# Transformer encoder layer with mixed attention, memory attention and routed experts

A Trainium2 kernel in Tile, and a series of changes to it. Each change is traced through the code, then its result is given.

The kernel normalizes the input, runs several attention and recurrent mixers and a memory attention, then routes each token to experts and adds the normalized residual. Expert weights are cut into twelve chunks a pair of experts, and `ering`, which has grown to 22 one-buffer slots before the pair loop, hands each chunk the next slot; `expert_ahead(pr + 1)` loads one pair ahead through `nc.sync`. `pair(pr)` runs two expert FFNs on the tensor engine, with the scalar and vector engines moving PSUM results into `pk` and `yhl`, and `combine` adds them into the `acc` banks. Pairs 1, 3 and 5 take two more ring slots in `gather_parts` for the high and low parts of `u`, from which the rows of the next four experts are gathered. Tile orders reads and writes of a tile, and the pair loop stands under `tc.manual_schedule()`.

## The inputs

The reference program's inputs, by name, type and shape:

~~~text
x: float32 [1, 256, 1024]
mem: float32 [1, 256, 1024]
ln_in_g: float32 [1024]
ln_in_b: float32 [1024]
w_in: float32 [1, 1024, 3588]
fox_fb: float32 [1, 4]
lam_q1: float32 [1, 32]
lam_k1: float32 [1, 32]
lam_q2: float32 [1, 32]
lam_k2: float32 [1, 32]
diff_norm_g: float32 [1, 64]
hgrn_lb: float32 [1, 512]
hgrn_norm_g: float32 [1, 128]
w_out: float32 [1, 1024, 1024]
mem_wq: float32 [1, 1024, 1024]
mem_wk: float32 [1, 1024, 1024]
mem_wv: float32 [1, 1024, 1024]
mem_wo: float32 [1, 1024, 1024]
router_w: float32 [1024, 16]
router_b: float32 [16]
w1: float32 [1, 16, 1024, 512]
w3: float32 [1, 16, 1024, 512]
w2: float32 [1, 16, 512, 1024]
ln_g: float32 [1, 3, 1024]
ln_b: float32 [1, 3, 1024]
~~~

## The kernel

This version passes the check below. Parts that the changes do not touch are left out, as marked.

~~~python
import math
from contextlib import ExitStack
import concourse.bass as bass
import concourse.tile as tile
from concourse import mybir
from concourse.masks import make_identity
from concourse._compat import with_exitstack
F32 = mybir.dt.float32
F32R = mybir.dt.float32r
BF = mybir.dt.bfloat16
I32 = mybir.dt.int32
AF = mybir.ActivationFunctionType
OP = mybir.AluOpType
AX = mybir.AxisListType
PSUM = bass.MemoryType.PSUM
P = 128
T = 256
D = 1024
KT = 8
NE = 16
FF = 512
CAP = 64
ALPHA = 2.0 ** 0.25
IALPHA = 1.0 / ALPHA
EPS = 1e-5
LAM_INIT = 0.2
NEG = -1e30
SLOT = 8 * 260
VECTOR = "K8 PT00 PT10 Q64 dT0 dy3 fk mq2"
SCALAR = "hi0 mv1"
WARM0 = 5
XO = 0
YL = 0
YM = 1
YR = 9
YH = 2
YD = 2
YS = 0
YB = 0
YF = 1
YK = 2
CHAINS = "dhfr"
POOL = "X2 fP0 pv2 wl.mo0.1 wl.mo2.1 wl.mo3.1 wl.mq2.0 wl.mq2.1"
# ... lines 44 to 52 left out
):
    nc = tc.nc
    V, S, G, TE = nc.vector, nc.scalar, nc.gpsimd, nc.tensor
    def tap(name, ap):
        if dbg is not None and name in dbg:
            nc.sync.dma_start(dbg[name], ap)
# ... lines 59 to 64 left out
    const = ctx.enter_context(tc.tile_pool(name="const", bufs=1))
    small = ctx.enter_context(tc.tile_pool(name="small", bufs=3))
    keep = ctx.enter_context(tc.tile_pool(name="keep", bufs=1))
    ringa = ctx.enter_context(tc.tile_pool(name="ringa", bufs=1))
    ps_ctx = ExitStack()
    pp_ = ps_ctx.enter_context(tc.tile_pool(name="pp", bufs=1, space=PSUM))
    pools = [None]
    ws = ctx.enter_context(tc.tile_pool(name="ws", bufs=1))
    xa = ctx.enter_context(tc.tile_pool(name="xa", bufs=1))
    mix_ctx = ExitStack()
    mix = mix_ctx.enter_context(tc.tile_pool(name="mix", bufs=1, side="right"))
    NA, NB_ = 3, 8
    cnt = [0]
    class Ring:
        def __init__(self, slots):
            self.slots, self.pos = slots, 0
        def next(self, n=SLOT, dt=F32):
            pool, tag, bufs = self.slots[self.pos % len(self.slots)]
            self.pos += 1
            cnt[0] += 1
            return pool.tile([P, n], dt, tag=tag, name=f"w_{cnt[0]}", bufs=bufs)
    class Slots:
        def __init__(self, pool, tag, n, shape, dt=F32):
            self.pool, self.shape, self.dt = pool, shape, dt
            self.free = [f"{tag}{i}" for i in range(n)]
            self.held = {}
        def get(self, name):
# ... lines 92 to 95 left out
            t = self.pool.tile(self.shape, self.dt, tag=tag, name=f"{name}_{cnt[0]}", bufs=1)
# ... lines 97 to 104 left out
        def put(self, t):
            self.free.append(self.held.pop(id(t))[0])
# ... lines 107 to 112 left out
    def t8(tag, dt=F32):
        cnt[0] += 1
        return xa.tile([P, KT, T], dt, tag=f"t8{tag}", name=f"t8{tag}_{cnt[0]}", bufs=1)
    def sm(shape, name, dt=F32, bufs=3):
        cnt[0] += 1
        return small.tile(shape, dt, tag=f"sm_{'_'.join(map(str, shape))}_{dt}", name=f"{name}_{cnt[0]}", bufs=bufs)
    def ps1(name):
        cnt[0] += 1
        n_ps[0] += 1
        return pools[0].tile([P, 512], F32, tag=f"p{(n_ps[0] - 1) % 4}", name=f"{name}_{cnt[0]}", bufs=1)
    xz = keep.tile([P, 2, D], F32, tag="xz", name="xz")
# ... lines 124 to 139 left out
    ident = const.tile([P, P], F32, tag="ident", name="ident")
    make_identity(nc, ident)
    epsc = const.tile([P, 2], F32, tag="epsc", name="epsc")
    G.memset(epsc[:, 0:1], EPS)
    G.memset(epsc[:, 1:2], EPS * IALPHA * IALPHA)
    gb0 = ws.tile([P, 2, D], F32, tag="act", name="gb0", bufs=1)
# ... lines 146 to 148 left out
    def load_gb(ln, t):
        gb = t.rearrange("p (a d) -> p a d", a=2)
        for i, a in enumerate((ln_g, ln_b)):
            nc.sync.dma_start(gb[:, i, :], a[0, ln:ln + 1, :].to_broadcast([P, D]))
        return gb
# ... lines 154 to 194 left out
    def do_split(full, a):
        hi, lo = a
        S.copy(hi, full)
        V.tensor_sub(lo, full, hi.bitcast(F32))
    def cols(kt):
        return slice(256 * (kt // 2) + kt % 2, 256 * (kt // 2) + 256, 2)
# ... lines 201 to 221 left out
    def split_w(j, half, which=(0, 1)):
        t, n = j.w
        if half == 0 and 0 in which:
            cnt[0] += 1
            i = jobs.index(j) % 2
            j.ws = tuple(ws.tile([P, SLOT], F32R, tag=f"{tag}{i}", name=f"{tag}_{cnt[0]}", bufs=1) for tag in ("wh", "wl"))
# ... lines 228 to 232 left out
    def parts(j):
        return tuple(a[:, :KT * j.n].rearrange("p (k n) -> p k n", k=KT) for a in j.ws)
    def proj_a(o, w, cb, a):
# ... lines 236 to 241 left out
        for kt in range(KT):
            TE.matmul(o, wl[:, kt, c], ah[:, kt, :], start=False, stop=(kt == KT - 1))
    def proj_b(o, w, tb, a, part=range(KT), first=True, last=True):
        wh, wl = w
        ah, al = a
# ... lines 247 to 252 left out
    PLACE = {}
    for eng, names in ((V, VECTOR), (S, SCALAR), (G, POOL)):
        PLACE.update((n, eng) for n in names.split())
    def on(name, usual):
        return PLACE.get(name, usual)
    def copy(name, usual, dst, src):
        eng = on(name, usual)
        (eng.copy if eng is S else eng.tensor_copy)(dst, src)
    LOGEXP, SILU = "natural_log_exp_and_others", "silu_and_others"
    def preload(name):
        S.preload_act_table_set(name)
    class Halves:
        def __init__(self, lo, hi):
            self.t = lo, hi
        def __getitem__(self, i):
            p, k, c = i
            if isinstance(k, int):
                return self.t[k // 4][p, k % 4, c]
            return self.t[k.start // 4][p, slice(k.start % 4, k.stop - k.start // 4 * 4), c]
    def act(dt=F32R):
        cnt[0] += 1
        return ws.tile([P, KT, T], dt, tag="act", name=f"act_{cnt[0]}", bufs=1)
    def act4(dt=F32R):
        cnt[0] += 1
        return ws.tile([P, 4, T], dt, tag="act4", name=f"act4_{cnt[0]}", bufs=2)
    def act_pair():
        return act(), Halves(act4(), act4())
    class Job:
        def __init__(self, name, src, c0, n, half, after=None):
            self.name, self.src, self.c0, self.n, self.half, self.after = name, src, c0, n, half, after
    WAIT = "wait"
    jobs, done, active = [], set(), []
    n_load, n_first, n_split, n_run = [0], [0], [0], [0]
    AHEAD = NA
    def loads_ahead(n):
        while n_load[0] < min(n, len(jobs)):
            j = jobs[n_load[0]]
            j.w = load_w(j.src, j.c0, j.n, parts=2 if n_load[0] == 0 else 1)
            n_load[0] += 1
    def first_ahead(n):
        while n_first[0] < min(n, 2 * len(jobs)):
            split_w(jobs[n_first[0] // 2], n_first[0] % 2, (0,))
            n_first[0] += 1
    def splits_ahead(n):
        while n_split[0] < min(n, 2 * len(jobs)):
            first_ahead(n_split[0] + 1)
            split_w(jobs[n_split[0] // 2], n_split[0] % 2, (1,))
            n_split[0] += 1
    def start(*gens):
        active.extend(gens)
    def tick():
        todo = list(active)
        while todo:
# ... lines 306 to 318 left out
            todo = blocked if moved else []
    def run_half(half, beside=tick, first=False):
        i = n_run[0]
        j = jobs[i]
# ... lines 323 to 333 left out
    def run(n=1, extra=None, first=False):
        for _ in range(n):
            for half in range(2):
                run_half(half, first=first)
            if extra:
                extra()
    def drain():
        while active:
            tick()
    def begin(g):
        next(g)
        start(g)
    def finish(g):
        for _ in g:
            pass
    def until(*names):
        while not all(n in done for n in names):
            yield WAIT
    def rows2(t):
        return t.rearrange("p k t -> p (k t)").rearrange("p (b c) -> p b c", b=2)
    def job_a(name, src, c0, a, evac):
        def half(j, cb):
            if cb == 0:
                j.ps = bj.get(name)
            proj_a(j.ps[:, cb * T:(cb + 1) * T], parts(j), cb, a)
        def after(j):
            evac(j.ps.rearrange("p (a t) -> p a t", a=2))
            bj.put(j.ps)
        jobs.append(Job(name, src, c0, 256, half, after))
    def job_b(name, src, c0, a, evac):
        def half(j, tb):
            if tb == 0:
                j.ps = bj.get(name)
            proj_b(j.ps[:, tb * 256:(tb + 1) * 256], parts(j), tb, a)
        def after(j):
            evac(j.ps.rearrange("p (a t) -> p a t", a=2))
            bj.put(j.ps)
        jobs.append(Job(name, src, c0, 256, half, after))
    def to(name, eng, dst):
        return lambda ps: copy(name, eng, dst, ps)
    def silu(dst, src):
        S.activation(dst, src, AF.Silu)
# ... lines 376 to 378 left out
    hc = mix.tile([P, 4, T], F32, tag="hc", name="hc")
    hck = mix.tile([P, 4, T], F32, tag="hck", name="hck")
    fq = mix.tile([P, 2, T], F32, tag="fq", name="fq")
    fk = mix.tile([P, 2, T], F32, tag="fk", name="fk")
    fv = mix.tile([P, 2, 256], F32, tag="fv", name="fv")
    dq = mix.tile([P, 2, T], F32, tag="dq", name="dq")
    dk = mix.tile([P, 2, T], F32, tag="dk", name="dk")
    dv = mix.tile([P, 2, 256], F32, tag="dv", name="dv")
    lf = mix.tile([P, 2, 4, 32], F32, tag="lf", name="lf")
# ... lines 388 to 390 left out
    def hq(): return hold["hq"]
    def hk(): return hold["hk"]
    def hv(): return rows2(hold["hvg"][:, 0:4, :])
    def hgs(): return rows2(hold["hvg"][:, 4:8, :])
    def bc(ap, n):
        return ap.to_broadcast(list(ap.shape[:-1]) + [n])
# ... lines 397 to 417 left out
        def half(j, cb):
            if cb == 0:
                j.ps = b1.get("hf")
            proj_a(j.ps[:, cb * T:(cb + 1) * T], parts(j), cb, hT)
        def after(j):
            if i == 0:
                preload(LOGEXP)
            start(hf_chain(i, j.ps))
# ... lines 426 to 434 left out
        def out(j, tb):
            V.tensor_add(j.fl[:, tb, :], j.ps[:, 256:260], fb)
            copy("fv", V, fv[:, tb, :], j.ps[:, :256])
            bj.put(j.ps)
# ... lines 439 to 447 left out
    def job_hi(i):
        job_b(f"hi{i}", w_in, 2564 + 256 * i, hT,
              lambda ps: copy(f"hi{i}", V, hv()[:, :, 256 * i:256 * i + 256], ps))
    def job_hg(i):
        def half(j, tb):
            if tb == 0:
                j.ps = bj.get("hg")
            proj_b(j.ps[:, tb * 256:(tb + 1) * 256], parts(j), tb, hT)
# ... lines 456 to 468 left out
    def job_hq(i):
        job_a(f"hq{i}", w_in, 1540 + 256 * i, hT, lambda ps: silu(hq()[:, 2 * i:2 * i + 2, :], ps))
    def job_mv(i):
        def evac(ps):
            if "mv" not in hold:
                hold["mv"] = keep.tile([P, 2, D], F32, tag="h", name="mv")
            copy(f"mv{i}", V, hold["mv"][:, :, 256 * i:256 * i + 256], ps)
        job_b(f"mv{i}", mem_wv, 256 * i, memT, evac)
    def job_mk(i):
        job_a(f"mk{i}", mem_wk, 256 * i, memT, to(f"mk{i}", S, kT[:, 2 * i:2 * i + 2, :]))
    def q_parts(hd):
        return [hold["qT"][:, 4 * (hd % 2) + 2 * n:4 * (hd % 2) + 2 * n + 2, :] for n in range(2)]
    def job_mq(i):
        def evac(ps):
            if "qT" not in hold:
                hold["qT"] = t8("B", F32R)
            do_split(ps, q_parts(i))
        job_a(f"mq{i}", mem_wq, 256 * i, h1T, evac)
    sts = {}
    def res_mm(ln, j, i, tb, a):
        proj_b(j.ps[:, :256], parts(j), tb, a)
    def res_out(ln, j, i, tb, ps=None):
        c = slice(256 * i, 256 * i + 256)
        if (ln, tb) not in sts:
            sts[ln, tb] = const.tile([P, 4, 6], F32, tag=f"st{tb}", name=f"st{ln}{tb}")
# ... lines 494 to 503 left out
        def after(j):
            res_out(ln, j, i, 1)
            bj.put(j.ps)
        jobs.append(Job(f"z{ln}{i}", wsrc, 256 * i, 256, half, after))
    yTs, h1T, at = [], [], []
    ORDER = ("mk0 mk1 mk2 hq0 hq1 hf0 hf1 dv dq dk fv fk hi0 fq hg0 hg1 hi1 mk3 mv0 wo0 wo1 wo2 wo3 mv1 mv2 mv3 mq0 mq1 mq2 mq3 mo0 mo1 mo2 mo3").split()
# ... lines 510 to 526 left out
    early = const.tile([P, 2 * KT * NE], F32, tag="early", name="early")
    rw = early[:, :KT * NE].rearrange("p (k e) -> p k e", k=KT)
    rb = const.tile([P, NE], F32, tag="rb", name="rb")
    bw = const.tile([P, NE], F32, tag="bw", name="bw")
    gbr = mix.tile([P, 2, KT], F32, tag="gbr", name="gbr")
    gbc = const.tile([P, 2, KT], F32, tag="gbc", name="gbc")
    fb = mix.tile([P, 4], F32, tag="fb", name="fb")
    vc = mix.tile([P, 2], F32, tag="vc", name="vc")
    lamv = mix.tile([P, 4, 32], F32, tag="lamv", name="lamv")
# ... lines 536 to 553 left out
    for n in range(4):
        trp.append((b1, bj)[n // 2].get("tr"))
        for k in range(4):
            c = 512 * (n % 2) + k * P
            TE.transpose(trp[n][:, k * P:(k + 1) * P], mt[:, n // 2, c:c + P], ident)
    def mem_part(n, lo):
        i = trp[n].rearrange("p (k t) -> p k t", k=4)
        hi_, lo_ = (a[:, n % 2 * 4:n % 2 * 4 + 4, n // 2 * P:n // 2 * P + P] for a in memT)
# ... lines 562 to 584 left out
    def two_out(j, i):
        S.copy(kT[:, 2 * i:2 * i + 2, :], j.two.rearrange("p (a t) -> p a t", a=2)[:, :, :T])
        b2.put(j.two)
# ... lines 588 to 609 left out
    def steps_of(g, n):
        for _ in range(n):
            next(g, None)
    def wh_of(i, half):
        split_w(jobs[i], half, (0,))
    def wl_of(i, half):
        split_w(jobs[i], half, (1,))
        n_first[0] = n_split[0] = max(n_split[0], 2 * i + half + 1)
    trx = {}
    def tr_in(tb, half):
        o = trx[tb, half] = (b1, bj)[tb].get("tr")
        for k in range(4):
            kt = 4 * half + k
            TE.transpose(o[:, k * P:(k + 1) * P], h[:, tb, kt * P:(kt + 1) * P], ident)
    def tr_hi(tb, half):
        S.copy(hT[0][:, 4 * half:4 * half + 4, tb * P:tb * P + P], trx[tb, half].rearrange("p (k t) -> p k t", k=4))
    def tr_lo(tb, half):
        hi, lo = (a[:, 4 * half:4 * half + 4, tb * P:tb * P + P] for a in hT)
        V.tensor_sub(lo, trx[tb, half].rearrange("p (k t) -> p k t", k=4), hi.bitcast(F32))
        (b1, bj)[tb].put(trx.pop((tb, half)))
    for n in range(4):
# ... lines 631 to 686 left out
    identb = mix.tile([P, P], BF, tag="identb", name="identb")
    make_identity(nc, identb)
    ones = mix.tile([P, P], F32, tag="ones", name="ones")
    G.memset(ones, 1.0)
    rowG = mix.tile([P, 2, P], F32, tag="rowG", name="rowG")
# ... lines 692 to 697 left out
    hsel = mix.tile([P, 4], F32R, tag="hsel", name="hsel")
# ... lines 699 to 704 left out
    foxm = mix.tile([P, P], BF, tag="foxm", name="foxm")
# ... lines 706 to 708 left out
    dfm = mix.tile([P, P], BF, tag="dfm", name="dfm")
    G.memset(dfm, 0.0)
    G.memset(dfm[0:64, 64:128], NEG)
    LEVELS = [128, 64, 32, 16, 8, 4, 2]
    lmask = {}
    for B in LEVELS[2:]:
        hb = B // 2
        m = mix.tile([P, P // B, hb], BF, tag=f"lm{B}", name=f"lm{B}")
# ... lines 717 to 722 left out
    ones_seg = mix.tile([P, 8, 64], BF, tag="ones_seg", name="ones_seg")
# ... lines 724 to 731 left out
    iota1 = const.tile([P, CAP], BF, tag="iota1", name="iota1")
    G.iota(iota1, pattern=[[1, CAP]], base=-256, channel_multiplier=0,
           allow_small_or_imprecise_dtypes=True)
    grp16 = const.tile([P, NE], BF, tag="grp16", name="grp16")
    G.iota(grp16, pattern=[[1, 4], [0, 4]], base=0, channel_multiplier=0,
           allow_small_or_imprecise_dtypes=True)
    iota16 = const.tile([P, NE], BF, tag="iota16", name="iota16")
    G.iota(iota16, pattern=[[1, NE]], base=0, channel_multiplier=0,
           allow_small_or_imprecise_dtypes=True)
    sel = const.tile([P, NE], F32, tag="sel", name="sel")
# ... lines 742 to 745 left out
    blk1 = mix.tile([P, P], F32, tag="blk1", name="blk1")
# ... lines 747 to 751 left out
    A = hA[:, :1024].rearrange("p (n t) -> p n t", n=8)
    A01 = hA[:, 1024:1536].rearrange("p (n t) -> p n t", n=4)
    G.memset(hA[:, :1024], 0.0)
    def apply_level(sp, B):
# ... lines 756 to 758 left out
        if B >= 64:
            for b in range(P // B):
                r = slice(b * B, b * B + hB)
                copy(f"A{B}", V, o[r, :, b, :], i[r, :, b, :])
        else:
            m = lmask[B].bitcast(mybir.dt.int16).unsqueeze(1).to_broadcast([P, 8, 64])
            V.copy_predicated(o, m.rearrange("p n (b x) -> p n b x", x=hB), i)
    def level_chain(B):
        X = yield from x4.need(f"X{B}")
# ... lines 768 to 770 left out
        if B <= 64:
            mid = cv[:, :, hB - 1:hB]
            on(f"K{B}", G).tensor_sub(xv[:, :, :hB], bc(mid, hB), kv[:, :, :hB])
            on(f"Q{B}", G).tensor_sub(xv[:, :, hB:], cv[:, :, hB:], bc(mid, hB))
            yield
            S.activation(X, X, AF.Exp)
# ... lines 777 to 806 left out
        if B == 256:
            copy("A01", S, A01, sp.rearrange("p (n t) -> p n t", n=4))
        else:
            apply_level(sp, B)
# ... lines 811 to 813 left out
    def diag_chain():
        X = yield from x4.need("kq")
# ... lines 816 to 827 left out
    def hgrn_chain():
# ... lines 829 to 868 left out
        for tb in range(2):
            o = pt[:, tb * 512:tb * 512 + 512].rearrange("p (n t) -> p n t", n=4)
            hi, lo = (a[:, 4:8, tb * P:(tb + 1) * P] for a in yTs)
            S.activation(hi, o, AF.Copy, scale=vc[:, 0:1])
            V.scalar_tensor_tensor(lo, o, vc[:, 0:1], hi.bitcast(F32), op0=OP.mult, op1=OP.subtract)
            yield
        b2.put(pt)
    def y_ready():
        yield from until("hq0", "hq1", "hg0", "hg1", "hf0", "hf1", "hi0", "hi1", "dq", "dk", "dv", "fq", "fk", "fv")
        if not yTs:
            yTs.extend((t8("B", F32R), t8("C", F32R)))
# ... lines 880 to 889 left out
    def fox_chain():
# ... lines 891 to 893 left out
        bt = mix.tile([P, 1536], F32R, tag="w6", name="bt", bufs=1)[:, 0:T]
        S.copy(hsel, hsel_t)
        ps = yield from b1.need("fb")
        for tb in range(2):
            TE.matmul(ps[:, tb * P:(tb + 1) * P], lf[:, tb].rearrange("p a b -> p (a b)"), rowG[:, tb, :],
                      start=True, stop=True)
        yield
        S.copy(bt, ps[:, :T])
        V.tensor_sub(bt[32:64], ps[32:64, :T], bt[32:64].bitcast(F32))
        b1.put(ps)
# ... lines 904 to 906 left out
        fP = mix.tile([P, 1536], F32, tag="fP", name="fP", bufs=1)
        pvs = []
        for tb in range(2):
# ... lines 910 to 939 left out
            b2.put(psl)
            pvs.append((pv, se, ns))
        yield
        for n, (pv, se, ns) in enumerate(pvs):
            r = sm([P, 4], "fr")
            V.reciprocal(r, se)
            on(f"fP{n}", V).tensor_mul(pv, pv, bc(r.unsqueeze(2), ns))
        yield
        PT = mix.tile([P, 1536], F32, tag="w6", name="PT", bufs=1)
        PT0 = PT[:, :1024].rearrange("p (h t) -> p h t", h=4)
        PT1 = PT[:, 1024:1536].rearrange("p (h t) -> p h t", h=4)
        for tb, sb in ((0, 0), (1, 0), (1, 1)):
# ... lines 952 to 955 left out
            ptv = pt.rearrange("p (h t) -> p h t", h=4)
            copy(f"PT{tb}{sb}", V if sb else S, PT1 if sb else PT0[:, :, tb * P:(tb + 1) * P], ptv)
            b1.put(pt)
        yield
# ... lines 960 to 971 left out
    DSC = 32 ** -0.5
    dst = {}
    def diff_prep():
        dg8 = mix.tile([P, 1], F32, tag="dg8", name="dg8")
# ... lines 976 to 981 left out
        lam = mix.tile([P, 1], F32, tag="lam", name="lam")
# ... lines 983 to 987 left out
    def diff_chain(hd):
# ... lines 989 to 1023 left out
        pt = yield from b1.need("dpt")
        for q, c0 in enumerate((0, 128, 256)):
            TE.transpose(pt[:, q * P:(q + 1) * P], e[:, 0, c0:c0 + P], ident)
        de.put(e)
        yield
        dT = yield from dT_.need("dT")
        copy(f"dT{hd}", S, dT, pt[:, :384])
        b1.put(pt)
        yield
# ... lines 1033 to 1043 left out
        while j not in dst:
            yield WAIT
        copy(f"dy{hd}", S, dst[j][rows, :T], o)
        b1.put(dyp)
        if hj == 0:
# ... lines 1049 to 1104 left out
    rb_pool = ctx.enter_context(tc.tile_pool(name="ringb", bufs=1, side="right"))
    ering = Ring([(rb_pool, f"wb{i}", 1) for i in range(NB_ - 1)])
    gb1 = load_gb(0, rb_pool.tile([P, 2048], F32, tag=f"wb{NB_ - 1}", name="gb1", bufs=1))
    LASTK, LK = 1, 4
    ends = []
    PIECES = {(NE - 1, 4): 2}
    def load_chunk(e, i, r=None):
        t = (r or ering).next(2048)
        if i < 4:
            src = (w1, w3)[i // 2][e, 512 * (i % 2):512 * (i % 2) + 512, :].rearrange("(j p k) n -> p j k n", p=P, k=2)
            nc.sync.dma_start(t.rearrange("p (j k n) -> p j k n", j=2, k=2), src)
            return t.rearrange("p (k n) -> p k n", k=4)
        if e < NE - 2 and r is None:
            tv = t.rearrange("p (k n) -> p k n", k=2)
            nc.sync.dma_start(tv, w2[e, 256 * (i - 4):256 * (i - 4) + 256, :].rearrange("(p k) n -> p k n", k=2))
            return tv
        tv = t.rearrange("p (k n) -> p k n", k=4)
        src = w2[e, :, 512 * (i - 4):512 * (i - 4) + 512].rearrange("(k p) n -> p k n", p=P)
        if e >= NE - 2 and i == 5 and r is None:
            ends.append((tv, src))
            if e == NE - 1:
                for c in (slice(0, 256), slice(256, 512)):
# ... lines 1127 to 1135 left out
    for pr in range(NE // 2):
        echunks += [(2 * pr + ee, i) for ee in range(2) for i in range(4)]
        echunks += [(2 * pr + ee, 4 + i) for i in range(2) for ee in range(2)]
    n_chunk = [0]
    experts = [[[None] * 6 for _ in range(2)] for _ in range(NE // 2)]
    def expert_chunks(n):
        for _ in range(min(n, len(echunks) - n_chunk[0])):
            e, i = echunks[n_chunk[0]]
            experts[e // 2][e % 2][i] = load_chunk(e, i)
            n_chunk[0] += 1
    def expert_ahead(pr):
        expert_chunks(12 * (pr + 1) - n_chunk[0])
    EPSA = EPS * IALPHA * IALPHA
    BANKS = "p0 p1 acc0 acc1 acc2 acc3 p2 p3"
    AT, LEAD = 2, 2
    ZA, ZB, ZC, R0, R1, R2 = 3, 2, 4, 3, 6, 0
    SEQ = lambda l, r: (l, r, l, r, r, l, r, l, r, l)
    def run_to(name, extra=None):
        while n_run[0] < len(ORDER) and ORDER[n_run[0]] != name:
            run(extra=extra)
    one_chunk = lambda: expert_chunks(1) if n_chunk[0] < NB_ - 1 else None
    def ln1_chain(tb):
        if tb:
            yield
        yield from ln_rows(h[:, tb, :], xz[:, tb, :], sts[0, tb], gb1, 1, EPSA, f"l1{tb}")
        yield from to_T(h[:, tb, :], tb, h1T)
# ... lines 1162 to 1165 left out
    for half in range(2):
        c = slice(4 * half, 4 * half + 4)
        run(extra=one_chunk)
        S.copy(kp[0][:, c], kT[:, c])
    run_to("mq0", one_chunk)
    drain()
    kp.append(t8("D", F32R))
    for half in range(2):
        c = slice(4 * half, 4 * half + 4)
# ... lines 1175 to 1177 left out
    def mem_chain(hd):
        psl = yield from b2.need("ml")
        (qh, ql), (kh, kl) = q_parts(hd), kp
        for tb in range(2):
            for n, (q, k) in enumerate(((qh, kh), (ql, kh), (qh, kl))):
                for kk in range(2):
                    TE.matmul(psl[:, tb * 256:(tb + 1) * 256], q[:, kk, tb * P:(tb + 1) * P], k[:, 2 * hd + kk, :],
                              start=(n == 0 and kk == 0), stop=(n == 2 and kk == 1))
        yield
        pv, pT = pmx[:, hd % 2, 0], pmx[:, hd % 2, 1]
# ... lines 1188 to 1197 left out
        yield
        copy(f"pT{hd}", S if hd % 2 else V, pT, pt.rearrange("p (s t) -> p s t", s=2))
        b1.put(pt)
        yield
# ... lines 1202 to 1213 left out
        if hd:
            (b2 if hd == 1 else b1).put(hold["pa"] if hd == 1 else pa)
    ering.slots += [(rb_pool, f"wb{NB_ - 1}", 1)] + [(xa, f"t8{t}", 1) for t in "EF"]
    mem = [mem_chain(hd) for hd in range(4)]
    def go(*heads):
        for hd in heads:
            next(mem[hd], None)
    nothing = lambda: None
    run_half(0, nothing)
    run_half(1, nothing)
# ... lines 1224 to 1239 left out
    def part(n, hd):
        for tb in range(2):
            proj_b(js[n].ps[:, tb * 256:(tb + 1) * 256], parts(js[n]), tb, at, range(2 * hd, 2 * hd + 2),
                   hd == 0 and tb == 0, hd == 3 and tb == 1)
    go(0, 3, 1, 3)
    part(0, 0)
# ... lines 1246 to 1255 left out
    finish(mem[3])
    ering.slots += [(xa, f"t8{t}", 1) for t in "ADB"] + [(keep, "h", 1)]
    expert_chunks(NB_ + 6 - n_chunk[0])
    splits_ahead(2 * i + 6)
# ... lines 1260 to 1273 left out
    scores = const.tile([P, 2, NE], F32, tag="scores", name="scores")
    selb = const.tile([P, 2, NE], BF, tag="selb", name="selb")
    gate = const.tile([P, 2, NE], F32, tag="gate", name="gate")
    pos = const.tile([P, 2, NE], BF, tag="pos", name="pos")
    pgT = const.tile([P, 2, P], F32R, tag="pgT", name="pgT")
    poh = const.tile([P, 2, 2 * P], F32R, tag="poh", name="poh")
    gs8 = const.tile([P, 2, 8], F32, tag="gs8", name="gs8")
    V.memset(gs8, NEG)
    pp = pp_.tile([P, 1024], F32, tag="b20", name="pos", bufs=1)
    lgp = pp_.tile([P, 1024], F32, tag="b21", name="lgp", bufs=1)
    lgs = [pp[:, 512:512 + NE]]
    def logits(tb, kts):
        for kt in kts:
            j = kt % 4
            TE.matmul(lgp[32 * j:32 * j + 32, tb * 512:tb * 512 + P], rw[:, kt // 2 * 2:kt // 2 * 2 + 2, :],
                      h2T[:, kt, tb * P:(tb + 1) * P], start=(kt < 4), stop=(kt >= 4))
    def logits_part(tb, eng):
        eng(h2T[:, 0, tb * P:(tb + 1) * P], lgp[:, tb * 512:tb * 512 + P])
    def logits_sum(tb):
        TE.matmul(lgs[tb], h2T[:, 0, tb * P:(tb + 1) * P], sel, start=True, stop=True)
    def route(tb):
# ... lines 1295 to 1339 left out
        for n in range(2):
            TE.matmul(o, strict[:, 0, :], o2[:, n, :], start=(tb == 0 and n == 0), stop=(n == 1))
        V.tensor_add(se, o2[:, 0, :], o2[:, 1, :])
        yield
    GC = 2 * NE
    def gates(tb):
# ... lines 1346 to 1350 left out
        V.tensor_scalar(gate[:, tb, :], oh, gsum, IALPHA, op0=OP.mult, op1=OP.mult)
        hi, lo = (idg[:, (1 - tb) * (P + GC) + i * NE:(1 - tb) * (P + GC) + (i + 1) * NE] for i in range(2))
        V.tensor_copy(hi, gate[:, tb, :])
        V.tensor_sub(lo, gate[:, tb, :], hi.bitcast(F32))
    u = xz
    def one_hot(q, tb, pos=pos):
        V.tensor_tensor(poh[:, tb].rearrange("p (e c) -> p e c", e=4),
                        iota1.unsqueeze(1).to_broadcast([P, 4, CAP]),
                        pos[:, tb, 4 * q:4 * q + 4].unsqueeze(2).to_broadcast([P, 4, CAP]), op=OP.is_equal)
    def gather_mm(i, xg, tb, parts, last=True):
        for k in range(2):
            for n, a in enumerate(parts):
                TE.matmul(xg[:, k * 256:(k + 1) * 256], a[:, cols(2 * i + k)],
                          poh[:, tb], start=(tb == 0 and k == 0 and n == 0), stop=(last and tb == 1 and k == 1 and n == len(parts) - 1))
    def tr_mm(tb, half, ks=range(4)):
        if (tb, half) not in trs:
# ... lines 1367 to 1370 left out
    def tr_out(tb, half, k=slice(0, 4)):
        ps = trs[tb, half]
        S.copy(h2T[:, 4 * half + k.start:4 * half + k.stop, tb * P:(tb + 1) * P], ps.rearrange("p (k t) -> p k t", k=4)[:, k])
        if k.stop == 4:
            b1.put(trs.pop((tb, half)))
    trs = {}
    rn = const.tile([P, 2, 2], F32, tag="rn", name="rn")
# ... lines 1378 to 1390 left out
    def hi_of_u(tb, half):
        c = halves[half]
        S.copy(uhi[tb][:, c], u[:, tb, c])
    def lo_of_u(tb, half, eng):
        c = halves[half]
        eng.tensor_sub(ulo[tb][:, c], u[:, tb, c], uhi[tb][:, c].bitcast(F32))
    def z_mm(n, tb, part=range(KT)):
        j = js[n]
        if part[0] == 0:
            j.ps = (bj if tb else b1).get("z")
        proj_b(j.ps[:, :256], parts(j), tb, at, part, part[0] == 0, part[-1] == KT - 1)
    def z_out(n, tb):
        res_out(1, js[n], 2 + n, tb)
        (bj if tb else b1).put(js[n].ps)
    def steps(*gens):
        for g in gens:
            next(g, None)
# ... lines 1408 to 1418 left out
    finish(l0)
    pool, tag, bufs = ring.slots[0]
    u0 = pool.tile([P, 2, D], F32R, tag=tag, name="u0", bufs=bufs)
    uhi, ulo = [u0[:, 0]], [u0[:, 1]]
# ... lines 1423 to 1426 left out
    logits(0, range(KT))
    logits_part(0, S.copy)
    z_out(0, 1)
    z_mm(1, 1, range(ZB))
# ... lines 1431 to 1439 left out
    lo_of_u(0, 1, V)
    ering.slots += [ring.slots[i] for i in (1, 2)] + [(ws, "wl0", 1), (ws, "wh0", 1), ring.slots[0]]
    expert_chunks(NA + 2)
    ering.slots += [(ws, "wh1", 1), (xa, "t8C", 1), (ws, "wl1", 1)]
    tr_mm(1, 1, range(2))
    tr_out(1, 1, slice(0, 2))
    z_out(1, 1)
    lg1 = bj.get("lg")
    lgs.append(lg1[:, :NE])
    logits(1, range(4))
    tr_mm(1, 1, range(2, 4))
    logits(1, range(4, 6))
    for a in (uhi, ulo):
        a.append(ws.tile([P, D], F32R, tag="act4", name="u1", bufs=2))
# ... lines 1454 to 1456 left out
    logits(1, range(6, KT))
    logits_part(1, S.copy)
    logits_sum(1)
    def busy(n):
        for _ in range(n):
            TE.matmul(lgp[:, :512], uhi[0][:, :P], uhi[0][:, :512], start=True, stop=True)
# ... lines 1463 to 1472 left out
    def gather0(i):
        xgs0[i] = (b1 if i < 2 else bj).get("xg")
        gather_mm(i, xgs0[i], 0, [uhi[0], ulo[0]])
# ... lines 1476 to 1486 left out
    TE.matmul(pc, strict[:, 1, :], selb[:, 1, :], start=False, stop=True)
    V.tensor_copy(pos, p2)
    cmax = sm([P, 1], "cmax")
    V.reduce_max(cmax, pc, axis=AX.X)
    cmaxi = const.tile([P, 1], I32, tag="cmaxi", name="cmaxi")
    V.tensor_copy(cmaxi, cmax)
    for n, a in enumerate((uhi[1], ulo[1])):
        for i in range(4):
            gather_mm(i, xgs0[i], 1, [a], last=(n == 1))
    preload(SILU)
    xg4 = ws.tile([P, KT, 2 * P], F32, tag="act", name="xg4", bufs=1)
# ... lines 1498 to 1508 left out
    idg = const.tile([P, 2 * KT * NE], F32R, tag="early", name="idg")
# ... lines 1510 to 1515 left out
    pools[0] = ctx.enter_context(tc.tile_pool(name="p8", bufs=1, space=PSUM, reuse_waits="tile"))
    yhl = ws.tile([P, 2, 512], F32R, tag="act4", name="yhl", bufs=2)
    pk = ws.tile([P, 4, 256], F32, tag="act4", name="pk", bufs=2)
    banks = {t: pools[0].tile([P, 512], F32, tag=t, name=t, bufs=1) for t in BANKS.split()}
    accs = [banks[f"acc{i}"] for i in range(4)]
    def acc(tb, part):
        return accs[tb] if part == 0 else accs[1 + part][:, tb * 256:tb * 256 + 256]
    PART = slice(0, 512), slice(512, 768), slice(768, 1024)
    OF = (0,), (1, 2)
    def load_rows():
        rows, gb = (ering.next(2048).rearrange("p (a d) -> p a d", a=2) for _ in range(2))
        for i, a in enumerate((ln_g, ln_b)):
            nc.sync.dma_start(rows[0:1, i, :], a[0, 1:2, :])
            G.partition_broadcast(gb[:, i, :], rows[0:1, i, :])
        return gb
    def h2_of_u(gb):
        for tb in range(2):
            V.tensor_mul(u[:, tb, :], u[:, tb, :], gb[:, 0, :])
            V.tensor_add(u[:, tb, :], u[:, tb, :], gb[:, 1, :])
    def residual(a):
        for tb in range(2):
            for part in range(3):
                for p in a:
                    TE.matmul(acc(tb, part), idg[:, GC:GC + P], p[:, tb, PART[part]], start=False, stop=False)
    gsl = const.tile([P, NE // 2], F32, tag="gsl", name="gsl")
    def gather_parts(a=None):
        if a is None:
            a = [ering.next(2048, F32R).rearrange("p (b d) -> p b d", b=2) for _ in range(2)]
            hold["parts"] = a
        for tb in range(2):
            S.copy(a[0][:, tb], u[:, tb])
            V.tensor_sub(a[1][:, tb], u[:, tb], a[0][:, tb].bitcast(F32))
        return a
# ... lines 1549 to 1558 left out
    def by_slots(pr):
        gt = ps1("gt")
        p = poh[:, :, pr % 2 * P:(pr % 2 + 1) * P]
        for tb in range(2):
            TE.matmul(gt[:, tb * (P + GC):(tb + 1) * (P + GC)], p[:, tb], idg[:, (1 - tb) * GC:(1 - tb) * GC + P + GC],
                      start=True, stop=True)
        V.tensor_copy(pgT, gt[:, :2 * (P + 2 * GC)].rearrange("p (b t) -> p b t", b=2)[:, :, :P])
        g = gt[:, P:P + 2 * GC].rearrange("p (b a e) -> p b a e", b=2, a=2)
        for ee in range(2):
            r = slice(64 * ee, 64 * ee + 64)
            e = 2 * pr + ee
            V.reduce_sum(gsl[r, pr:pr + 1], g[r, :, :, e], axis=AX.XY)
    def stage1(pr, ee, we, beside=()):
        hp = []
        beside = list(beside)
        for wi in range(2):
            hps = ps1(f"h{wi}")
            for kt in range(KT):
                for half in range(2):
                    TE.matmul(hps[64 * half:64 * half + 64, :256], xg4[:, kt, (2 * (pr % 2) + ee) * CAP:(2 * (pr % 2) + ee + 1) * CAP],
                              we[2 * wi + kt // 4][:, kt % 4, half * 256:half * 256 + 256],
                              start=(kt == 0), stop=(kt == KT - 1))
                if kt % 4 == 3 and beside:
                    beside.pop(0)()
            hp.append(hps)
        hid = pk[:, ee]
        S.activation(hid, hp[0][:, :256], AF.Silu)
        V.tensor_mul(hid, hid, hp[1][:, :256])
    def hid_T(ee, last=False):
        hid = pk[:, ee].rearrange("p (c q) -> p c q", c=2) if last else pk[:, ee].rearrange("p (q c) -> p c q", c=2)
        hps = ps1("hidT")
        for c in range(2):
            TE.transpose(hps[:, c * P:(c + 1) * P], hid[:, c, :], ident)
        hidT = pk[:, 2 + ee].rearrange("p (c f s) -> p c f s", c=2, f=2)
        S.copy(hidT, hps[:, :2 * P].rearrange("p (c f s) -> p c f s", c=2, f=2))
        return hidT
    ALL = slice(0, 512)
    def stage2(half, hidTs, wss, yp, c=ALL, kts=range(4)):
        for kt in kts:
            for ee in range(2):
                TE.matmul(yp[64 * ee:64 * ee + 64, c], hidTs[ee][:, kt % 2, kt // 2, :],
                          wss[ee][4 + half][:, kt, c], start=(kt == 0), stop=(kt == 3))
    def stage2_rows(hidTs, wss, yps):
        for j in range(2):
            for k in range(2):
                for half in range(2):
                    for ee in range(2):
                        TE.matmul(yps[half][64 * ee:64 * ee + 64], hidTs[ee][:, k, j, :],
                                  wss[ee][4 + j][:, k, 512 * half:512 * half + 512],
                                  start=(j == 0 and k == 0), stop=(j == 1 and k == 1))
    def split_y(pr, yp, c=ALL, yhl=yhl):
        S.activation(yhl[:, 0, c], yp[:, c], AF.Copy, scale=gsl[:, pr:pr + 1])
        V.scalar_tensor_tensor(yhl[:, 1, c], yp[:, c], gsl[:, pr:pr + 1], yhl[:, 0, c].bitcast(F32),
                               op0=OP.mult, op1=OP.subtract)
    def combine(parts, first=False, last=False, yhl=yhl):
        for i in range(2):
            for tb in range(2):
                for p in parts:
                    b = PART[p].start % 512
                    TE.matmul(acc(tb, p), pgT[:, tb, :], yhl[:, i, b:b + PART[p].stop - PART[p].start],
                              start=(first and i == 0 and (p == 0 or tb == 0)),
                              stop=(last and i == 1 and (p == 0 or tb == 1)))
    def overflow(slots):
        hx, hid2 = (slots[i][0].tile([P, 2048], F32, tag=slots[i][1], name=f"ov{i}", bufs=slots[i][2])
                    for i in range(2))
        hx = hx.rearrange("p (k t) -> p k t", k=KT)
        hid2 = hid2.rearrange("p (a b c) -> p a b c", a=2, b=2)
        wr = Ring(slots[2:])
        for tb in range(2):
            finish(to_T(u[:, tb, :], tb, full=hx))
        go = scores
        V.tensor_scalar(go, pos, CAP - 256.0, None, op0=OP.is_ge)
        V.tensor_mul(go, go, gate)
        for e in range(NE):
            for wi in range(2):
                we = [load_chunk(e, 2 * wi + i, wr) for i in range(2)]
                for tb in range(2):
                    hps = ps1(f"oh{wi}")
                    for kt in range(KT):
                        TE.matmul(hps, hx[:, kt, tb * P:(tb + 1) * P], we[kt // 4][:, kt % 4, :],
                                  start=(kt == 0), stop=(kt == KT - 1))
                    if wi == 0:
                        S.activation(hid2[:, 0, tb], hps, AF.Silu)
                    else:
                        V.scalar_tensor_tensor(hid2[:, 0, tb], hps, go[:, tb, e:e + 1], hid2[:, 0, tb],
                                               op0=OP.mult, op1=OP.mult)
            for tb in range(2):
                tp = ps1("ohT")
                for c in range(4):
                    TE.transpose(tp[:, c * P:(c + 1) * P], hid2[:, 0, tb, c * P:(c + 1) * P], ident)
                V.tensor_copy(hid2[:, 1, tb], tp)
            we = [load_chunk(e, 4 + i, wr) for i in range(2)]
            for tb in range(2):
                for part in range(3):
                    b = PART[part].start % 512
                    for kt in range(4):
                        TE.matmul(acc(tb, part), hid2[:, 1, tb, kt * P:(kt + 1) * P],
                                  we[part > 0][:, kt, b:b + PART[part].stop - PART[part].start], start=False, stop=False)
    LAST = NE // 2 - 1
    RV, RES = 1, 4
    def first_half(pr, yp):
        combine(OF[0], pr == 0)
        split_y(pr, yp)
    nothing = lambda: None
    later = [()]
    def pair(pr):
        wss = experts[pr]
        stage1(pr, 0, wss[0], later[0])
        stage1(pr, 1, wss[1])
        if pr % 2:
            a = gather_parts()
        hidTs = [hid_T(0)]
        if pr:
            combine(OF[1], pr == 1)
        hidTs.append(hid_T(1))
        by_slots(pr)
        if pr % 2:
            for tb in range(2):
                one_hot(pr // 2 + 1, tb)
        yps = [ps1("y") for _ in range(2)]
        stage2_rows(hidTs, wss, yps)
        split_y(pr, yps[0])
        between = lambda: first_half(pr, yps[1])
        if pr == LAST - 1:
            split_y(pr, yps[1], yhl=yhl2)
        elif pr % 2:
            gather(a, between)
        later[0] = () if pr % 2 else (nothing, between)
    def last_pair():
        wss = experts[LAST]
        stage1(LAST, 0, wss[0], (lambda: combine(OF[0]), lambda: combine(OF[1], yhl=yhl2)))
        hidTs = [hid_T(0, True)]
        stage1(LAST, 1, wss[1])
        by_slots(LAST)
        hidTs.append(hid_T(1, True))
        sts = [sm([P, 4, 6], "st", bufs=2) for _ in range(2)]
        def stats(part):
            for k in range(2 if part == 0 else 1):
                for tb in range(2):
                    V.bn_stats(sts[tb][:, part + k if part == 0 else part + 1, :], acc(tb, part)[:, k * 256:k * 256 + 256])
        y0, y1, y2 = ps1("y"), ps1("y"), ps1("y")
        stage2(0, hidTs, wss, y0)
        split_y(LAST, y0)
        q = slice(0, 256), slice(256, 512)
        stage2(1, hidTs, wss, y1, q[0], range(LK))
        combine((0,), last=True)
        stage2(1, hidTs, wss, y1, q[0], range(LK, 4))
        split_y(LAST, y1, q[0], yhl2)
        stats(0)
        stage2(1, hidTs, wss, y2, q[1], range(2))
        combine((1,), last=True, yhl=yhl2)
        stage2(1, hidTs, wss, y2, q[1], range(2, 4))
        stats(1)
        split_y(LAST, y2, q[1], yhl2)
        combine((2,), last=True, yhl=yhl2)
        stats(2)
        return sts
    with tc.manual_schedule():
        for pr in range(LAST):
            if pr == RES:
                gb = load_rows()
            expert_ahead(pr + 1)
            if pr == LAST - 1:
                n = len(ering.slots)
                rest = [ering.slots[(ering.pos + i) % n] for i in range(n - 16)]
                yhl2 = rest[3][0].tile([P, 2048], F32R, tag=rest[3][1], name="yhl2", bufs=rest[3][2])
                yhl2 = yhl2[:, :1024].rearrange("p (a c) -> p a c", a=2)
            pair(pr)
            if pr == RES + 1:
                h2_of_u(gb)
                h2p = gather_parts(hold["parts"])
            if pr == LAST - 1:
                residual(h2p)
            if pr == RV:
                rv = nc.values_load(cmaxi[0:1, 0:1], min_val=0, max_val=T)
        gb3, rows = (rest[i][0].tile([P, 2048], F32, tag=rest[i][1], name=f"gb3{i}", bufs=rest[i][2])
                     for i in range(2))
        gb3 = gb3.rearrange("p (a d) -> p a d", a=2)
        for i, a in enumerate((ln_g, ln_b)):
            nc.sync.dma_start(rows[0:1, i * D:(i + 1) * D], a[0, 2:3, :])
            G.partition_broadcast(gb3[:, i, :], rows[0:1, i * D:(i + 1) * D])
    with tc.If(rv > CAP):
        overflow(rest[1:3] + rest[4:])
    with tc.manual_schedule():
        sts = last_pair()
# ... lines 1744 to 1747 left out
        r = sm([P, 2], "rstd")
        pool, tag, bufs = rest[2]
        o = pool.tile([P, 2, D], F32, tag=tag, name="o", bufs=bufs)
        def first(tb, part):
            c = PART[part]
            V.scalar_tensor_tensor(o[:, tb, c], acc(tb, part), mv[:, tb, 0:1], gb3[:, 0, c], op0=OP.subtract, op1=OP.mult)
        def second(tb, part):
            d = o[:, tb, PART[part]]
            V.scalar_tensor_tensor(d, d, r[:, tb:tb + 1], gb3[:, 1, PART[part]], op0=OP.mult, op1=OP.add)
        def store(tb, c):
            nc.sync.dma_start(out[tb * P:(tb + 1) * P, c], o[:, tb, c])
# ... lines 1759 to 1765 left out
        def normal(tb, part):
            S.activation(o[:, tb, PART[part]], acc(tb, part), AF.Identity, scale=r[:, tb:tb + 1], bias=nmr[:, tb:tb + 1])
# ... lines 1768 to 1784 left out
_INS = ['x', 'mem', 'ln_in_g', 'ln_in_b', 'w_in', 'fox_fb', 'lam_q1', 'lam_k1', 'lam_q2', 'lam_k2',
        'diff_norm_g', 'hgrn_norm_g', 'w_out', 'mem_wq', 'mem_wk', 'mem_wv', 'mem_wo',
        'router_w', 'router_b', 'w1', 'w3', 'w2', 'ln_g', 'ln_b']
_OUTS = [((1, 256, 1024), 'float32')]
def kernel(**inputs):
# ... lines 1790 to 1796 left out
    for name in _INS:
        a = _np.ascontiguousarray(inputs[name])
        arrays[f"in_{name}_dram"] = a
        args.append(nc.dram_tensor(f"in_{name}_dram", a.shape, _mybir.dt.from_np(a.dtype), kind="ExternalInput").ap())
    for i, (shape, dtype) in enumerate(_OUTS):
        dt = _mybir.dt.from_np(_np.dtype(dtype))
        args.append(nc.dram_tensor(f"out_{i}_dram", shape, dt, kind="ExternalOutput").ap())
    with _tile.TileContext(nc) as tc:
        encoder_kernel(tc, *args)
    r = _run(nc, [arrays], core_ids=[0])
    got = tuple(r.results[0][f"out_{i}_dram"] for i in range(len(_OUTS)))
    return got[0]
~~~

## The check

Each version is built for the chip and then run in the instruction-level simulator with its race detector on. The run must end, and the outputs must be finite and agree with the reference within bounds. A version can fail by a data race (a PSUM bank conflict among them), a semaphore race, a deadlock, NaN or inf, wrong values, a read of memory that it has not written, or a refusal by the build. The simulator fills memory that was never written with NaN and refuses most reads of bytes that still belong to an earlier tile. Tile gives a tile its slot at its first write; tiles of one tag take their slots in the order in which the code first writes them, while other ready work may be reordered; a deadlock over slots is found when the kernel is built.

## Change 1, to the kernel above

~~~diff
--- before.py
+++ after.py
@@ -1606,6 +1606,27 @@
                         TE.matmul(yps[half][64 * ee:64 * ee + 64], hidTs[ee][:, k, j, :],
                                   wss[ee][4 + j][:, k, 512 * half:512 * half + 512],
                                   start=(j == 0 and k == 0), stop=(j == 1 and k == 1))
+    def split_w2(wss, j, k, slot):
+        pool, tag, bufs = slot
+        cnt[0] += 1
+        wh = pool.tile([P, 2, D], F32R, tag=tag, name=f"w2h_{cnt[0]}", bufs=bufs)
+        wl = []
+        for ee in range(2):
+            w = wss[ee][4 + j][:, k, :]
+            S.copy(wh[:, ee], w)
+            V.tensor_sub(w.bitcast(F32R), w, wh[:, ee].bitcast(F32))
+            wl.append(w.bitcast(F32R))
+        return [wh[:, ee] for ee in range(2)], wl
+    def stage2_parts(hidTs, ws2, yps):
+        for jk in range(4):
+            j, k = divmod(jk, 2)
+            wh, wl = ws2[jk]
+            for half in range(2):
+                c = slice(512 * half, 512 * half + 512)
+                for n, (w, part) in enumerate(((wh, 0), (wl, 0), (wh, 1))):
+                    for ee in range(2):
+                        TE.matmul(yps[half][64 * ee:64 * ee + 64], hidTs[ee][part][:, k, j, :], w[ee][:, c],
+                                  start=(jk == 0 and n == 0), stop=(jk == 3 and n == 2))
     def split_y(pr, yp, c=ALL, yhl=yhl):
         S.activation(yhl[:, 0, c], yp[:, c], AF.Copy, scale=gsl[:, pr:pr + 1])
         V.scalar_tensor_tensor(yhl[:, 1, c], yp[:, c], gsl[:, pr:pr + 1], yhl[:, 0, c].bitcast(F32),
@@ -1655,7 +1676,8 @@
                         TE.matmul(acc(tb, part), hid2[:, 1, tb, kt * P:(kt + 1) * P],
                                   we[part > 0][:, kt, b:b + PART[part].stop - PART[part].start], start=False, stop=False)
     LAST = NE // 2 - 1
-    RV, RES = 1, 4
+    RV, RES, W0 = 1, 5, 99
+    whs = []
     def first_half(pr, yp):
         combine(OF[0], pr == 0)
         split_y(pr, yp)
~~~

This change adds the uncalled helpers `split_w2` and `stage2_parts` and the names `W0` and `whs`, and raises `RES` to 5, moving `load_rows` and `h2_of_u` one pair later. Two things are to be checked: whether the `gb` slot can stay held until `h2_of_u` after `pair(6)` without a circular wait, and whether `hold["parts"]` from `pair(5)` is intact for `gather_parts` and `residual`.

Positions in `ering` can be counted. Before `pr` 5 there are 72 chunks and four parts, so `load_rows` takes 76 and 77, and `gb` sits in slot 77 % 22 = 11. Chunks 72 to 83 follow at 78 to 89, the parts of `pair(5)` at 90 and 91, chunks 84 to 95 at 92 to 103. Slot 11 comes round at 99, chunk 91, which is `(15, 3)`. Only `last_pair` reads it, and the weight DMAs behind it, chunks 92 to 95, also belong to experts 14 and 15. `pair(6)` therefore finishes while that DMA waits, `h2_of_u` reads `gb`, and the slot is released.

The parts lie in slots 2 and 3, which held chunks 64 and 65, `(11, 0)` and `(11, 1)`, read by `stage1(5, 1, ...)` ahead of `gather_parts`. Position 112 would be the next use of slot 2, but the chunks end at 103, `pair(6)` is even and takes no parts, and `rest` is slots 16 to 21. At `pr` 6 the branch `if pr == RES + 1:` stands before `if pr == LAST - 1:`, so `h2p` is rewritten from the finished `u` before `residual(h2p)` reads it.

Verdict: it passes the check.

Result: the version passed the check.

## Change 2, on top of change 1

~~~diff
--- before.py
+++ after.py
@@ -1568,7 +1568,7 @@
             r = slice(64 * ee, 64 * ee + 64)
             e = 2 * pr + ee
             V.reduce_sum(gsl[r, pr:pr + 1], g[r, :, :, e], axis=AX.XY)
-    def stage1(pr, ee, we, beside=()):
+    def stage1(pr, ee, we, beside=(), mid=lambda: None):
         hp = []
         beside = list(beside)
         for wi in range(2):
@@ -1581,16 +1581,23 @@
                 if kt % 4 == 3 and beside:
                     beside.pop(0)()
             hp.append(hps)
+        mid()
         hid = pk[:, ee]
         S.activation(hid, hp[0][:, :256], AF.Silu)
         V.tensor_mul(hid, hid, hp[1][:, :256])
-    def hid_T(ee, last=False):
+    def hid_T(ee, last=False, split=False):
         hid = pk[:, ee].rearrange("p (c q) -> p c q", c=2) if last else pk[:, ee].rearrange("p (q c) -> p c q", c=2)
         hps = ps1("hidT")
         for c in range(2):
             TE.transpose(hps[:, c * P:(c + 1) * P], hid[:, c, :], ident)
         hidT = pk[:, 2 + ee].rearrange("p (c f s) -> p c f s", c=2, f=2)
-        S.copy(hidT, hps[:, :2 * P].rearrange("p (c f s) -> p c f s", c=2, f=2))
+        o = hps[:, :2 * P].rearrange("p (c f s) -> p c f s", c=2, f=2)
+        if split:
+            hi, lo = hidT.bitcast(F32R), pk[:, ee].rearrange("p (c f s) -> p c f s", c=2, f=2).bitcast(F32R)
+            S.copy(hi, o)
+            V.tensor_sub(lo, o, hidT)
+            return hi, lo
+        S.copy(hidT, o)
         return hidT
     ALL = slice(0, 512)
     def stage2(half, hidTs, wss, yp, c=ALL, kts=range(4)):
@@ -1676,7 +1683,7 @@
                         TE.matmul(acc(tb, part), hid2[:, 1, tb, kt * P:(kt + 1) * P],
                                   we[part > 0][:, kt, b:b + PART[part].stop - PART[part].start], start=False, stop=False)
     LAST = NE // 2 - 1
-    RV, RES, W0 = 1, 5, 99
+    RV, RES, W0 = 1, 5, 5
     whs = []
     def first_half(pr, yp):
         combine(OF[0], pr == 0)
@@ -1685,20 +1692,29 @@
     later = [()]
     def pair(pr):
         wss = experts[pr]
-        stage1(pr, 0, wss[0], later[0])
-        stage1(pr, 1, wss[1])
+        split = pr >= W0
+        ws2 = []
+        def split_row(jk):
+            if split:
+                ws2.append(split_w2(wss, jk // 2, jk % 2, whs[jk]))
+        stage1(pr, 0, wss[0], later[0], mid=lambda: (split_row(0), split_row(1)))
+        split_row(2)
+        stage1(pr, 1, wss[1], mid=lambda: split_row(3))
         if pr % 2:
             a = gather_parts()
-        hidTs = [hid_T(0)]
+        hidTs = [hid_T(0, split=split)]
         if pr:
             combine(OF[1], pr == 1)
-        hidTs.append(hid_T(1))
+        hidTs.append(hid_T(1, split=split))
         by_slots(pr)
         if pr % 2:
             for tb in range(2):
                 one_hot(pr // 2 + 1, tb)
         yps = [ps1("y") for _ in range(2)]
-        stage2_rows(hidTs, wss, yps)
+        if split:
+            stage2_parts(hidTs, ws2, yps)
+        else:
+            stage2_rows(hidTs, wss, yps)
         split_y(pr, yps[0])
         between = lambda: first_half(pr, yps[1])
         if pr == LAST - 1:
@@ -1737,16 +1753,22 @@
         return sts
     with tc.manual_schedule():
         for pr in range(LAST):
+            if pr == W0:
+                n = len(ering.slots)
+                order = [ering.slots[(ering.pos + i) % n] for i in range(n)]
+                whs += order[:4]
+                ering.slots, ering.pos = order[4:], 0
             if pr == RES:
                 gb = load_rows()
             expert_ahead(pr + 1)
             if pr == LAST - 1:
                 n = len(ering.slots)
                 rest = [ering.slots[(ering.pos + i) % n] for i in range(n - 16)]
+                rest = [whs[1], whs[2], whs[0], rest[0], rest[1], whs[3]]
                 yhl2 = rest[3][0].tile([P, 2048], F32R, tag=rest[3][1], name="yhl2", bufs=rest[3][2])
                 yhl2 = yhl2[:, :1024].rearrange("p (a c) -> p a c", a=2)
             pair(pr)
-            if pr == RES + 1:
+            if pr == RES:
                 h2_of_u(gb)
                 h2p = gather_parts(hold["parts"])
             if pr == LAST - 1:
~~~

This change splits w2 and the hidden activations into high and low parts from pair 5, reserves four ring slots as `whs`, rebuilds `rest`, and runs `h2_of_u` after `pair(RES)`. Two things are to be checked: whether the slots that `gather_parts` takes in `pair(5)` are released without a circular wait in the shortened ring, and whether `lo` overwrites `pk[:, ee]` only after its transposes.

At `pr` 5 `ering.pos` is 76, slot 10. `whs` takes slots 10 to 13; the other 18, beginning at slot 14, start again at position 0. `load_rows` takes 0 and 1, chunks 72 to 83 take 2 to 13, and `gather_parts` in `pair(5)` takes 14 and 15. Position 14 is tag `wb6`, which holds chunk 68, `(10, 4)`, a w2 chunk of pair 5. `split_w2` leaves its low part there, and `stage2_parts` reads it as `wl`.

So `S.copy(a[0][:, tb], u[:, tb])` waits for `stage2_parts` of the same pair. Those matmuls need `hidTs`, written by `S.copy(hi, o)` in `hid_T`, which the code issues after `gather_parts`. The Trainium skill (PSUM — Partial Sum Buffer) calls ScalarE's queue strict FIFO, so under `tc.manual_schedule()` that copy cannot pass the waiting one. The circle is closed. Position 16, tag `t8E`, the first chunk of pair 7, waits likewise for w2 chunk 70.

`V.tensor_sub(lo, o, hidT)` reads the `o` that both transposes fill, so `pk[:, ee]` has been read by then; the deadlock stands regardless.

Verdict: it deadlocks.

Result: the version deadlocked.

~~~text
DeadlockException: Deadlock detected!
Tile w_466_4267 (needed by I-4269, InstTensorCopy from kernel.py::1546) is waiting for a slot of tag 'wb6' of pool 'ringb' (bufs=1); all of that tag's slots are held by w_431_4017.
Tile w_477_4409 (needed by I-4410, InstDMACopy from kernel.py::1115) is waiting for a slot of tag 't8E' of pool 'xa' (bufs=1); all of that tag's slots are held by w_433_4021.
If the tiles on a line above must be live at the same time, raise bufs= for their tag or give some of them another tag.
  line 1848, in kernel: with _tile.TileContext(nc) as tc:
~~~

## Change 3, on top of change 1

~~~diff
--- before.py
+++ after.py
@@ -1568,7 +1568,7 @@
             r = slice(64 * ee, 64 * ee + 64)
             e = 2 * pr + ee
             V.reduce_sum(gsl[r, pr:pr + 1], g[r, :, :, e], axis=AX.XY)
-    def stage1(pr, ee, we, beside=()):
+    def stage1(pr, ee, we, beside=(), mid=lambda: None):
         hp = []
         beside = list(beside)
         for wi in range(2):
@@ -1581,10 +1581,11 @@
                 if kt % 4 == 3 and beside:
                     beside.pop(0)()
             hp.append(hps)
+        mid()
         hid = pk[:, ee]
         S.activation(hid, hp[0][:, :256], AF.Silu)
         V.tensor_mul(hid, hid, hp[1][:, :256])
-    def hid_T(ee, last=False):
+    def hid_T(ee, last=False, split=False):
         hid = pk[:, ee].rearrange("p (c q) -> p c q", c=2) if last else pk[:, ee].rearrange("p (q c) -> p c q", c=2)
         hps = ps1("hidT")
         for c in range(2):
@@ -1685,20 +1686,29 @@
     later = [()]
     def pair(pr):
         wss = experts[pr]
-        stage1(pr, 0, wss[0], later[0])
-        stage1(pr, 1, wss[1])
+        split = pr >= W0
+        ws2 = []
+        def split_row(jk):
+            if split:
+                ws2.append(split_w2(wss, jk // 2, jk % 2, whs[jk]))
+        stage1(pr, 0, wss[0], later[0], mid=lambda: (split_row(0), split_row(1)))
+        split_row(2)
         if pr % 2:
             a = gather_parts()
-        hidTs = [hid_T(0)]
+        stage1(pr, 1, wss[1], mid=lambda: split_row(3))
+        hidTs = [hid_T(0, split=split)]
         if pr:
             combine(OF[1], pr == 1)
-        hidTs.append(hid_T(1))
+        hidTs.append(hid_T(1, split=split))
         by_slots(pr)
         if pr % 2:
             for tb in range(2):
                 one_hot(pr // 2 + 1, tb)
         yps = [ps1("y") for _ in range(2)]
-        stage2_rows(hidTs, wss, yps)
+        if split:
+            stage2_parts(hidTs, ws2, yps)
+        else:
+            stage2_rows(hidTs, wss, yps)
         split_y(pr, yps[0])
         between = lambda: first_half(pr, yps[1])
         if pr == LAST - 1:
@@ -1737,16 +1747,22 @@
         return sts
     with tc.manual_schedule():
         for pr in range(LAST):
+            if pr == W0:
+                n = len(ering.slots)
+                order = [ering.slots[(ering.pos + i) % n] for i in range(n)]
+                whs += order[:4]
+                ering.slots, ering.pos = order[4:], 0
             if pr == RES:
                 gb = load_rows()
             expert_ahead(pr + 1)
             if pr == LAST - 1:
                 n = len(ering.slots)
                 rest = [ering.slots[(ering.pos + i) % n] for i in range(n - 16)]
+                pass
                 yhl2 = rest[3][0].tile([P, 2048], F32R, tag=rest[3][1], name="yhl2", bufs=rest[3][2])
                 yhl2 = yhl2[:, :1024].rearrange("p (a c) -> p a c", a=2)
             pair(pr)
-            if pr == RES + 1:
+            if pr == RES:
                 h2_of_u(gb)
                 h2p = gather_parts(hold["parts"])
             if pr == LAST - 1:
~~~

This change adds the `W0`-gated path to `pair`, an unused `split` argument to `hid_T`, an earlier `gather_parts`, and `h2_of_u` after `pair(RES)`. Two things are to be checked: whether the copies in `gather_parts` can wait for their slots without holding up the matmuls that release them, and whether `hold["parts"]`, rewritten after `pair(5)`, keeps its contents until `residual`.

The copies of `gather_parts` in `pair(5)` go to positions 90 and 91. Slots 2 and 3 then hold positions 68 and 69, chunks `(11, 0)` and `(11, 1)`, and their readers are the first sixteen matmuls of `stage1(5, 1, ...)`, issued after the copies. The matmuls of `stage1(5, 1, ...)` write banks that held `yps` of `pair(4)`; `split_y` has read both, the second by `between` in `stage1(5, 0, ...)`, ahead of the copies. The `Silu` behind the copies only consumes the matmuls' results. The tensor engine therefore proceeds and releases the slots. For pairs 1 and 3 the replaced chunks are `(2, 2)`, `(2, 3)` and `(6, 2)`, `(6, 3)`, read in `stage1(pr, 0, ...)`.

After `pair(5)`, `gather_parts(hold["parts"])` rewrites the same two tiles and takes no new slot; Tile holds the writes behind the gather's reads. At `pr` 6 chunks 84 to 95 take positions 92 to 103, slots 4 to 15, and `rest` lists slots 16 to 21. No tile claims slots 2 or 3 before `residual(h2p)`. `W0` is 99, so `hid_T` never receives `split` as True.

Verdict: it passes the check.

Result: the version passed the check.

## Change 4, on top of change 3

~~~diff
--- before.py
+++ after.py
@@ -1591,7 +1591,13 @@
         for c in range(2):
             TE.transpose(hps[:, c * P:(c + 1) * P], hid[:, c, :], ident)
         hidT = pk[:, 2 + ee].rearrange("p (c f s) -> p c f s", c=2, f=2)
-        S.copy(hidT, hps[:, :2 * P].rearrange("p (c f s) -> p c f s", c=2, f=2))
+        o = hps[:, :2 * P].rearrange("p (c f s) -> p c f s", c=2, f=2)
+        if split:
+            hi, lo = hidT.bitcast(F32R), pk[:, ee].rearrange("p (c f s) -> p c f s", c=2, f=2).bitcast(F32R)
+            S.copy(hi, o)
+            V.tensor_sub(lo, o, hidT)
+            return hi, lo
+        S.copy(hidT, o)
         return hidT
     ALL = slice(0, 512)
     def stage2(half, hidTs, wss, yp, c=ALL, kts=range(4)):
@@ -1677,7 +1683,7 @@
                         TE.matmul(acc(tb, part), hid2[:, 1, tb, kt * P:(kt + 1) * P],
                                   we[part > 0][:, kt, b:b + PART[part].stop - PART[part].start], start=False, stop=False)
     LAST = NE // 2 - 1
-    RV, RES, W0 = 1, 5, 99
+    RV, RES, W0 = 1, 5, 2
     whs = []
     def first_half(pr, yp):
         combine(OF[0], pr == 0)
@@ -1758,7 +1764,7 @@
             if pr == LAST - 1:
                 n = len(ering.slots)
                 rest = [ering.slots[(ering.pos + i) % n] for i in range(n - 16)]
-                pass
+                rest = [whs[1], whs[2], rest[0], whs[0], rest[1], whs[3]]
                 yhl2 = rest[3][0].tile([P, 2048], F32R, tag=rest[3][1], name="yhl2", bufs=rest[3][2])
                 yhl2 = yhl2[:, :1024].rearrange("p (a c) -> p a c", a=2)
             pair(pr)
~~~

This change fills in the `split` branch of `hid_T`, sets `W0` to 2 so that pairs 2 to 6 use split parts, and builds `rest` from `whs` and ring slots. Two things are to be checked: whether `yhl2` is first written after the last read of `whs[0]` in `pair(6)`, and whether the slots `gather_parts` takes in `pair(5)` are released without a circular wait.

`yhl2` is `rest[3]`, now `whs[0]`, which in `pair(6)` also holds the high part for `jk` 0. `split_y(pr, yps[1], yhl=yhl2)` reads `yps[1]`, whose last matmul belongs to `jk` 3. The `jk` 0 reads are past by then, so this place holds.

At `pr` 2 `ering.pos` is 38, slot 16. `whs` takes slots 16 to 19, and 18 slots from slot 20 restart at 0. Chunks 36 to 59 take 0 to 23, `pair(3)`'s parts 24 and 25, chunks 60 to 71 take 26 to 37, `load_rows` 38 and 39, chunks 72 to 83 take 40 to 51, and `pair(5)`'s parts 52 and 53. 52 % 18 = 16 is `ring.slots[1]`, held by position 34, chunk 68, `(10, 4)`.

`stage2_parts` reads that w2 chunk in place as `wl`, so the copy in `gather_parts` waits for it. `stage2_parts` waits for `S.copy(hi, o)` in `hid_T`, issued later on ScalarE's queue, strict FIFO by the Trainium skill (PSUM — Partial Sum Buffer). Neither moves; chunk 84, in `t8C`, likewise waits for chunk 70.

Verdict: it deadlocks.

Result: the version deadlocked.

~~~text
DeadlockException: Deadlock detected!
Tile w_475_4388 (needed by I-4390, InstTensorCopy from kernel.py::1546) is waiting for a slot of tag 'wa1' of pool 'ringa' (bufs=1); all of that tag's slots are held by w_439_4125.
Tile w_489_4571 (needed by I-4572, InstDMACopy from kernel.py::1115) is waiting for a slot of tag 't8C' of pool 'xa' (bufs=1); all of that tag's slots are held by w_441_4129.
If the tiles on a line above must be live at the same time, raise bufs= for their tag or give some of them another tag.
  line 1848, in kernel: with _tile.TileContext(nc) as tc:
~~~
